# A change to a kernel

A Trainium2 kernel in raw Bass. Each change is traced through the code before it is run; then its result is given, and at the end why.

## The inputs

From the reference program:

~~~python
D_MODEL = 1024
BATCH = 1
SEQ = 256
DEPTH = 2
N_MIXERS = 2
N_RET_LAYERS = (DEPTH + 1) // 2
N_CONV_LAYERS = DEPTH // 2
RET_HEADS = D_MODEL // 256
RET_QK_DIM = D_MODEL // RET_HEADS
RET_V_DIM = 2 * D_MODEL // RET_HEADS
RET_CHUNK = 128
ROPE_BASE = 10000.0
CONV_WIDTH = 31
FF_DIM = 7 * D_MODEL // 2
N_EXPERTS = 8
TOP_K = 2
EPS = 1e-6
kernel_name = "hybrid_retention_conformer_moe"
_drawn_inputs = setup_inputs
def setup_inputs(seed: int = 0) -> dict:
    key = jax.random.key(seed)
    ks = jax.random.split(key, 20)
    f32 = jnp.float32
    D, F, E = D_MODEL, FF_DIM, N_EXPERTS
    ret_in = 2 * RET_HEADS * RET_QK_DIM + 2 * RET_HEADS * RET_V_DIM
    ret_v = RET_HEADS * RET_V_DIM
    def nrm(k, shape, fan_in):
        return jax.random.normal(k, shape, f32) * (fan_in ** -0.5)
    def gain(k, shape):
        return 1.0 + 0.02 * jax.random.normal(k, shape, f32)
    def bias(k, shape):
        return 0.02 * jax.random.normal(k, shape, f32)
    return {
        "x": jax.random.normal(ks[0], (BATCH, SEQ, D), f32),
        "positions": jnp.broadcast_to(jnp.arange(SEQ, dtype=jnp.int32)[None, :], (BATCH, SEQ)),
        "norm_mix_g": gain(ks[1], (DEPTH, D)),
        "norm_ffn_g": gain(ks[2], (DEPTH, D)),
        "final_norm_g": gain(ks[3], (D,)),
        "ret_w_in": nrm(ks[4], (N_RET_LAYERS, D, ret_in), D),
        "ret_w_out": nrm(ks[5], (N_RET_LAYERS, ret_v, D), ret_v),
        "conv_w_pw1": nrm(ks[6], (N_CONV_LAYERS, D, 2 * D), D),
        "conv_b_pw1": bias(ks[7], (N_CONV_LAYERS, 2 * D)),
        "conv_w_dw": nrm(ks[8], (N_CONV_LAYERS, CONV_WIDTH, D), CONV_WIDTH),
        "conv_b_dw": bias(ks[9], (N_CONV_LAYERS, D)),
        "conv_ln_g": gain(ks[10], (N_CONV_LAYERS, D)),
        "conv_ln_b": bias(ks[11], (N_CONV_LAYERS, D)),
        "conv_w_pw2": nrm(ks[12], (N_CONV_LAYERS, D, D), D),
        "conv_b_pw2": bias(ks[13], (N_CONV_LAYERS, D)),
        "ffn_w_gu": nrm(ks[14], (N_RET_LAYERS, D, 2 * F), D),
        "ffn_w_down": nrm(ks[15], (N_RET_LAYERS, F, D), F),
        "moe_w_router": nrm(ks[16], (N_CONV_LAYERS, D, E), D),
        "moe_w_gu": nrm(ks[17], (N_CONV_LAYERS, E, D, 2 * F), D),
        "moe_w_down": nrm(ks[18], (N_CONV_LAYERS, E, F, D), F),
    }
def setup_inputs(seed=0):
    import zlib
    import numpy as np
    out = dict(_drawn_inputs(seed))
    spreads = {}
    factors = {'final_norm_g': 9.07,
     'conv_b_pw1': 3.942,
     'conv_ln_g': 2.844,
     'conv_ln_b': 6.661,
     'conv_b_pw2': 4.827}
    for name, (base, spread) in spreads.items():
        noise = np.random.default_rng([zlib.crc32(name.encode()), seed]).standard_normal(out[name].shape)
        drawn = base * np.exp(spread * noise) if base else spread * noise
        out[name] = __import__('jax').numpy.asarray(drawn.astype(out[name].dtype))
    for name, factor in factors.items():
        out[name] = (out[name] * factor).astype(out[name].dtype)
    return out
~~~

## The kernel

This version passes the check below. Parts that the changes do not touch are left out, as marked.

~~~python
import numpy as np
import concourse.bass as bass
from concourse import mybir
from contextlib import ExitStack
SEQ, D, P = 256, 1024, 128
TILES = SEQ // P
HEADS, DQK, DV = 4, 256, 512
FF, NE = 3584, 8
TAPS = 31
EPS = 1e-6
BANK = 512
DC = D // P
RAW, SPLIT = 6, 3
# ... lines 14 to 22 left out
FULL, HALF_FULL = 1, 2
FEW, WIDE = 3, 4
MOE_BLOCKS = STEPS * STEP_BLOCKS
HALF = P // 2
VECTOR_CHUNKS = 5
QUARTER = D // 4
SOLO, MAINS, SIDE = 3, 4, 7
B_MAIN = B_MOE + SOLO * MOE_BLOCKS
S_MAIN = STEPS + SOLO * STEPS
MIXED = 8
ROUND = STEPS + 2
def trunk(nc, x, positions, norm_mix_g, norm_ffn_g, final_norm_g, ret_w_in, ret_w_out, conv_w_pw1,
# ... lines 35 to 39 left out
    with ctx:
# ... lines 41 to 57 left out
        xh, xl, xmix = xx[:, :, :, 0:P], xx[:, :, :, P:2 * P], xx[:, :, :, HALF:HALF + P]
# ... lines 59 to 61 left out
        ident, earlier, ones, iota, fold, share = (mats[:, i, :] for i in range(6))
# ... lines 63 to 87 left out
        S = at("S", [P, 2, 384], f32, r_at + 8192)
# ... lines 89 to 95 left out
        hT = at("hT", [P, 4, TILES, 2 * P], f32r, stage_at)
        hTh, hTl, hTmix = hT[:, :, :, 0:P], hT[:, :, :, P:2 * P], hT[:, :, :, HALF:HALF + P]
        sgate = at("sgate", [P, TILES, BANK], f32, stage_at + 8192)
        hid = at("hid", [P, TILES, BANK], f32, stage_at + 12288)
# ... lines 100 to 105 stand in the diff
        sq = at("sq", [P, DC, SEQ], f32, conv_at + 8192)
        unread = at("unread", [P, TILES, D], f32, conv_at + 16384)
        unread3 = at("unread3", [P, TILES, D], f32, conv_at)
        uT = at("uT", [P, DC, PAD + SEQ], f32, conv_at + 16384)
# ... lines 110 to 163 left out
        bank = [ctx.enter_context(nc.psum_tensor(f"bank{i}", [P, BANK], f32)) for i in range(8)]
# ... lines 165 to 170 left out
        pe_done = sem("pe_done")
        L = {n: sem(f"ld_{n}") for n in ("x0", "x1", "pos", "gain0", "gain1", "gain2", "gain3", "gain4", "mats", "ident",
# ... lines 173 to 201 left out
        silu_done = sem("silu_done")
        hid_done = sem("hid_done")
        hT_ps = sem("hT_ps")
        hTh_done = sem("hTh_done")
        hTl_done = sem("hTl_done")
# ... lines 207 to 288 left out
        dve_seq = sem("dve_seq")
# ... lines 290 to 309 left out
        def home(block, six=0):
# ... lines 311 to 316 left out
        def landings(block, six=0):
# ... lines 318 to 329 left out
            each = (STEPS - 1) // PARTS
            return range(part * each, (part + 1) * each)
        def absolute(block, six):
# ... lines 333 to 338 stand in the diff
            return eng.value_load(plan[0:1, 1, bass.ds(e, 1)], min_val=0, max_val=4)
        block = ctx.enter_context(nc.Block())
        @block.sync
        def _(sp):
            for t in range(TILES):
                sp.dma_start(res[:, t, :], x[0, t * P:(t + 1) * P, :]).then_inc(L[f"x{t}"], 16)
            def load(base, src, six=0):
                base, six = absolute(base, six)
                place = home(base, six)
                before = user_before(base) if isinstance(six, int) and base < B_MOE + MOE_BLOCKS else base - RAW
                if before >= 0:
                    sp.wait_ge(lo_done, before + 1 + 6 * six)
# ... lines 351 to 356 left out
                dst = ring[place][:, :].rearrange("p (c n) -> p c n", c=src.shape[1])
                sp.dma_start(dst, src).then_inc(landed_in[place], 16)
# ... lines 359 to 460 left out
        def _(pool):
# ... lines 462 to 497 left out
            def own(ins):
                seq[0] += 1
                ins.then_inc(pool_seq, 1)
                pool.wait_ge(pool_seq, seq[0])
# ... lines 502 to 511 left out
            before = route[:, 0:64].rearrange("p (a b) -> p a b", a=NE)
# ... lines 513 to 543 left out
            for h in range(2):
                nc.gpsimd.dma_start(flat[1][h * HALF:(h + 1) * HALF, :], by_slot[0:HALF, :]).then_inc(table_read, 16)
# ... lines 546 to 574 left out
        def _(act):
            seq = [0]
            def own(ins):
                seq[0] += 1
                ins.then_inc(act_seq, 1)
                act.wait_ge(act_seq, seq[0])
            act.dma_start(mats[:, 0, :], c_mats[:, 0, :]).then_inc(L["ident"], 16)
# ... lines 582 to 592 left out
            def hi(base, six=0):
                base, six = absolute(base, six)
                place = home(base, six)
                act.wait_ge(landed_in[place], 16 * landings(base, six) + 16 * six)
                if base >= SPLIT:
                    act.wait_ge(pe_done, base - SPLIT + 1 + 6 * six)
                nc.scalar.activation(whi[base % SPLIT][:, :], ring[place][:, :], ACT.Copy).then_inc(hi_done, 1)
            def xh_evac(k, tiles=range(TILES)):
                for t in tiles:
                    for q in range(2):
                        act.wait_ge(zT_done, 4 * k + 2 * t + q + 1)
                        nc.scalar.activation(xh[:, 4 * q:4 * q + 4, t, :],
                                             bank[2 * t + q][:, :].rearrange("p (c n) -> p c n", c=4),
                                             ACT.Copy).then_inc(xh_done, 1)
# ... lines 607 to 613 left out
            def vg(n):
                act.wait_ge(pe_done, 2 * n + 2)
# ... lines 616 to 621 left out
            for n in range(1, 12):
                hi(2 * n)
                hi(2 * n + 1)
                if n == 1:
                    act.wait_ge(small_ps, 1)
                    nc.scalar.activation(smallT[:, :], bank[4][:, 256:304], ACT.Copy).then_inc(small_sb, 1)
                    nc.scalar.activation(wdwT[:, :], bank[4][:, 0:248], ACT.Copy).then_inc(small_sb, 1)
# ... lines 629 to 636 left out
            for h in range(HEADS):
                act.wait_ge(qkT_done, 2 * h + 1)
                nc.scalar.activation(qT[:, 2 * h:2 * h + 2, :], bank[QKT[2 * h]][:, :].rearrange("p (c n) -> p c n", c=2),
                                     ACT.Copy).then_inc(qTc, 1)
# ... lines 641 to 646 left out
            def oTh_evac(h):
                for t in range(TILES):
                    act.wait_ge(oT_ps, 2 * h + t + 1)
                    nc.scalar.activation(oTh[:, 4 * h:4 * h + 4, t * P:(t + 1) * P],
                                         bank[6 + t][:, :].rearrange("p (c n) -> p c n", c=4), ACT.Copy).then_inc(oTh_done, 1)
# ... lines 652 to 673 left out
            def silu(s, before, tiles, scaled=False):
                act.wait_ge(pe_done, before)
                if s is not None:
                    act.wait_ge(hid_done, 2 * s)
                for t in range(tiles):
                    if scaled:
                        act.wait_ge(rstd_done, 4)
                        last = nc.scalar.activation(sgate[:, t, :], bank[t][:, :], ACT.Silu, scale=rstd[:, t:t + 1])
                    else:
                        last = nc.scalar.activation(sgate[:, t, :], bank[t][:, :], ACT.Silu)
                last.then_inc(silu_done, 2)
            def hTh_evac(s, tiles):
                act.wait_ge(hT_ps, 2 * s)
# ... lines 687 to 689 left out
                last.then_inc(hTh_done, 1)
# ... lines 691 to 724 left out
            def gate_sigmoid(q):
                act.wait_ge(pe_done, B_PW1 + 2 * q + 2)
# ... lines 727 to 765 left out
            for t in range(TILES):
                act.wait_ge(lnr_done, 1)
                nc.scalar.activation(diag[:, t, :], ident, ACT.Copy, scale=lnv[:, 1, t:t + 1]).then_inc(lnd_done, 1)
            for c in range(DC):
# ... lines 770 to 772 left out
                nc.scalar.activation(xh[:, c, :, :], y[:, c, :].rearrange("p (t n) -> p t n", t=TILES), ACT.Copy).then_inc(vh_done, 1)
# ... lines 774 to 776 left out
            for t in range(TILES):
# ... lines 778 to 780 left out
                nc.scalar.activation(hT32[:, 0:4, t * P:(t + 1) * P],
                                     bank[2 * t][:, :].rearrange("p (c n) -> p c n", c=4), ACT.Copy).then_inc(hT32_done, 1)
            squares(3, (1,))
            for t in range(TILES):
                act.wait_ge(lgT_ps, t + 1)
                nc.scalar.activation(lgT[:, t * P:(t + 1) * P], bank[4 + t][0:NE, 0:P], ACT.Copy).then_inc(lgT_done, 1)
            for t in range(TILES):
                act.wait_ge(z_done, 12 + 2 * t + 2)
                act.wait_ge(rstd_done, 6 + t + 1)
                nc.scalar.activation(z[:, t, :], z[:, t, :], ACT.Copy, scale=rstd[:, t:t + 1]).then_inc(zn_done, 1)
            hi(B_MOE + 2)
            nc.scalar.activation(identr[:, :], ident, ACT.Copy).then_inc(identr_done, 1)
# ... lines 793 to 798 left out
            def xh_gathered(e, banks=bank):
                for q in range(2):
                    act.wait_ge(gather_ps, 2 * e + q + 1)
                    nc.scalar.activation(xh[:, 4 * q:4 * q + 4, 0, :], banks[q][:, :].rearrange("p (c n) -> p c n", c=4),
                                         ACT.Copy).then_inc(xeh_done, 1)
            def xh_gathered2(n):
                act.wait_ge(gather2_ps, n + 1)
                for q in range(2):
                    last = nc.scalar.activation(xh[:, 4 * q:4 * q + 4, 1, :],
                                                bank[2 + q][:, :].rearrange("p (c n) -> p c n", c=4), ACT.Copy)
                last.then_inc(xeh2_done, 1)
            def ohT_evac(e, tiles):
                act.wait_ge(ohT_ps, e + 1)
                nc.scalar.activation(onehotT[:, 0:tiles, :],
                                     bank[6][:, 0:tiles * SEQ].rearrange("p (s n) -> p s n", s=tiles),
                                     ACT.Copy).then_inc(ohT_done, 1)
            def y_hi(used):
                act.wait_ge(pe_done, used)
                for n in range(2):
                    nc.scalar.activation(yh[:, 0, n * BANK:(n + 1) * BANK], DOWN[0][n][:, :], ACT.Copy).then_inc(yh_done, 1)
            def y_hi2(used):
                act.wait_ge(pe_done, used)
                for n in range(2):
                    last = nc.scalar.activation(yh[:, 1, n * BANK:(n + 1) * BANK], DOWN[1][n][:, :], ACT.Copy)
                last.then_inc(y2h_done, 1)
            def expert_front(e, tiles):
# ... lines 825 to 833 left out
                silu(done, B_MOE + 2 + 6 * six, tiles)
# ... lines 835 to 837 left out
            def expert_step(e, i, tiles):
# ... lines 839 to 843 left out
                silu(done + 1 + i, B_MOE + 6 + 6 * (six + i), tiles)
# ... lines 845 to 849 left out
            def gate_out(s, before):
                act.wait_ge(pe_done, before)
                act.wait_ge(hid_done, 2 * s)
                act.wait_ge(hT_ps, 2 * s)
                nc.scalar.activation(gate_in, bank[0][:, :], ACT.Copy).then_inc(silu_done, 1)
            def up_out(before):
                act.wait_ge(pe_done, before)
                nc.scalar.activation(up_in, bank[2][:, :], ACT.Copy).then_inc(hid_done, 1)
            def gate_silu(s):
                act.wait_ge(hT_ps, 2 * s + 1)
                nc.scalar.activation(gateT, bank[0][:, 0:2 * P].rearrange("p (c n) -> p c n", c=4),
                                     ACT.Silu).then_inc(silu_done, 1)
            def hidT_hi(s):
                act.wait_ge(hid_done, 2 * s)
                nc.scalar.activation(hT[:, :, 0, HALF:P], hidT, ACT.Copy).then_inc(hTh_done, 1)
            def few_front(e):
# ... lines 866 to 870 left out
                gate_out(done, B_MOE + 2 + 6 * six)
                hi(B_MOE + 4, six)
                hi(B_MOE + 5, six)
                up_out(B_MOE + 4 + 6 * six)
                gate_silu(done)
                ohT_evac(e, 1)
            def few_step(e, i):
                six, done = STEPS * e, STEPS * e + STEPS
                hi(B_MOE + 6, six + i)
                hidT_hi(done + 1 + i)
                hi(B_MOE + 7, six + i)
                hi(B_MOE + 8, six + i)
                gate_out(done + 1 + i, B_MOE + 6 + 6 * (six + i))
                hi(B_MOE + 9, six + i)
                hi(B_MOE + 10, six + i)
                up_out(B_MOE + 8 + 6 * (six + i))
                gate_silu(done + 1 + i)
                hi(B_MOE + 11, six + i)
            def few_end(e):
                hidT_hi(STEPS * e + 2 * STEPS)
            def side_gates_out(before):
                act.wait_ge(pe_done, before)
                nc.scalar.activation(side_hid[:, 1, :], SIDE_BANKS[1][:, :], ACT.Copy).then_inc(gate1_out, 1)
                nc.scalar.activation(side_hid[:, 0, :], SIDE_BANKS[0][:, :], ACT.Silu)
            def side_gate_silu(n):
                act.wait_ge(gate1_ps, n)
                nc.scalar.activation(side_hid[:, 1, :], SIDE_BANKS[1][:, :], ACT.Silu).then_inc(side_silu_done, 1)
            def side_hT_hi(n):
                act.wait_ge(side_hT_ps, n)
                for t in range(TILES):
                    last = nc.scalar.activation(side_hT[:, :, t, 0:P],
                                                SIDE_BANKS[t][:, :].rearrange("p (c n) -> p c n", c=4), ACT.Copy)
# ... lines 903 to 920 stand in the diff
                    b = B_MAIN + 4 + MIXED * k
                    hidden_hi(s + k + 1, kind)
                    hi(b + 2, six)
# ... lines 924 to 927 left out
                    gates(s + k + 1, b + 2 + 6 * six, kind)
                    if k == 1:
                        side_gate_silu(n)
                    if k == 2:
                        side_hT_hi(n)
# ... lines 933 to 939 stand in the diff
                    mixed_steps(i, w, kind)
                hidden_hi(S_MAIN + STEPS * (i + 1), kind)
            def next_main(i, kind):
                six, s = ROUND * i, S_MAIN + STEPS * (i + 1)
# ... lines 944 to 949 stand in the diff
                for j in range(2, 5):
                    hi(base + j, six)
                gates(s, base + 2 + 6 * six, kind)
                hi(base + 5, six)
# ... lines 954 to 959 stand in the diff
                for n in range(2):
                    nc.scalar.activation(yh[:, 0, n * BANK:(n + 1) * BANK], SIDE_DOWN[0][n][:, :], ACT.Copy).then_inc(yh_done, 1)
                nc.scalar.activation(yh[:, 1, :], acc[:, :], ACT.Copy).then_inc(side_yh_done, 1)
            def last_round(kind):
                i = MAINS - 1
                six, s = ROUND * i, S_MAIN + STEPS * i
# ... lines 966 to 971 left out
            def main_onehotT_out(i):
                act.wait_ge(ohT_ps, i + SOLO + 1)
                nc.scalar.activation(onehotT[:, 0, :], bank[3][:, 0:SEQ], ACT.Copy).then_inc(ohT_done, 1)
# ... lines 975 to 996 left out
            def solo_body(e, need):
                if isinstance(e, int):
                    for part in range(PARTS):
                        with act.If(need < 1):
                            part_few(e, part)
                        with act.Else():
                            with act.If(need > 1):
                                part_full(e, part, 2)
                            with act.Else():
                                part_full(e, part, 1)
                else:
# ... lines 1008 to 1012 left out
                    with act.Else():
                        with act.If(need > 1):
                            whole_full(e, 2)
                        with act.Else():
# ... lines 1017 to 1025 left out
                    y_hi2(B_MOE + MOE_BLOCKS + 6 * STEPS * e)
            solo(0)
            with act.Fori(1, SOLO) as e:
                solo(e)
# ... lines 1030 to 1045 stand in the diff
            nc.scalar.activation(side_onehotT[:, :, :], bank[4][:, :].rearrange("p (s n) -> p s n", s=2),
                                 ACT.Copy).then_inc(side_ohT_done, 1)
            act.wait_ge(side_gather_ps, 1)
            for q in range(4):
                for t, xb in enumerate((xb0, xb1)):
                    nc.scalar.activation(xb[:, 2 * q:2 * q + 2, 0:P], SIDE_ROWS[q][:, :, t, :],
                                         ACT.Copy).then_inc(side_xh_done, 1)
            with act.Fori(0, MAINS - 1) as i:
# ... lines 1054 to 1056 left out
                with act.If(need_of(act, i + SOLO) < 1):
                    main_round(i, FEW)
                with act.Else():
                    main_round(i, FULL)
# ... lines 1061 to 1066 left out
                with act.If(need_of(act, i + SOLO + 1) < 1):
                    next_main(i, FEW)
                with act.Else():
                    next_main(i, FULL)
            main_onehotT_out(MAINS - 1)
            with act.If(need_of(act, SOLO + MAINS - 1) < 1):
                last_round(FEW)
            with act.Else():
                last_round(FULL)
            act.wait_ge(pe_done, B_MOE + MOE_BLOCKS * NE)
            for n in range(2):
                nc.scalar.activation(last_yh[:, n * BANK:(n + 1) * BANK], DOWN[0][n][:, :], ACT.Copy).then_inc(yh_done, 1)
            squares(4)
        @block.vector
        def _(dve):
            seq = [0]
            def own(ins):
                seq[0] += 1
                ins.then_inc(dve_seq, 1)
                dve.wait_ge(dve_seq, seq[0])
            def lo(base, six=0):
                base, six = absolute(base, six)
                dve.wait_ge(hi_done, base + 1 + 6 * six)
                nc.vector.tensor_tensor(wlo[base % SPLIT][:, :], ring[home(base, six)][:, :],
                                        whi[base % SPLIT][:, :].bitcast(f32), ALU.subtract).then_inc(lo_done, 1)
# ... lines 1092 to 1151 left out
            def rope(n):
                dve.wait_ge(pe_done, 2 * n + 2)
                if n == 0:
                    dve.wait_ge(trig_done, 2)
                for t in range(TILES):
                    src = bank[2 * (n % 3) + t][:, :].rearrange("p (a d) -> p a d", a=4)
# ... lines 1158 to 1228 left out
            def residual(n, used, banks=DOWN):
                for t in range(TILES):
                    if t == 0:
                        dve.wait_ge(half_down, n)
                    else:
                        dve.wait_ge(pe_done, used)
# ... lines 1235 to 1258 left out
            dve.wait_ge(pe_done, B_FFN)
# ... lines 1260 to 1265 left out
            def hidden_scaled(s, used):
                dve.wait_ge(pe_done, used)
                dve.wait_ge(silu_done, 2 * s + 2)
# ... lines 1269 to 1271 left out
                last.then_inc(hid_done, 2)
            def hidden(s, used, tiles):
                dve.wait_ge(pe_done, used)
                dve.wait_ge(silu_done, 2 * s + 2)
                for t in range(tiles):
                    last = nc.vector.tensor_tensor(hid[:, t, :], bank[2 + t][:, :], sgate[:, t, :], ALU.mult)
                last.then_inc(hid_done, 2)
            def hTl_evac(s, tiles):
                dve.wait_ge(hTh_done, s)
# ... lines 1281 to 1283 left out
                last.then_inc(hTl_done, 1)
# ... lines 1285 to 1404 left out
            dve.wait_ge(pe_done, B_MOE)
# ... lines 1406 to 1420 left out
            before = route[:, 0:64].rearrange("p (a b) -> p a b", a=NE)
# ... lines 1422 to 1490 left out
            def in_order(dst, src, rows):
                picked = w64[:, :, :, :].rearrange("p i t (a b) -> p (i t) a b", a=NE)[:, 0:rows]
                own(nc.vector.tensor_tensor(picked, src.unsqueeze(2).to_broadcast([P, rows, NE, NE]),
# ... lines 1494 to 1537 left out
            def expert_front(e, tiles):
# ... lines 1539 to 1548 left out
                hidden(done, B_MOE + 4 + 6 * six, tiles)
                lo(B_MOE + 4, six)
                lo(B_MOE + 5, six)
            def expert_step(e, i, tiles):
# ... lines 1553 to 1556 left out
                hidden(done + 1 + i, B_MOE + 8 + 6 * (six + i), tiles)
# ... lines 1558 to 1561 left out
            def hidT_product(s):
                dve.wait_ge(hT_ps, 2 * s + 2)
                dve.wait_ge(silu_done, 2 * s + 2)
                nc.vector.tensor_tensor(hidT, bank[2][:, 0:2 * P].rearrange("p (c n) -> p c n", c=4), gateT,
                                        ALU.mult).then_inc(hid_done, 1)
            def hidT_lo(s):
                dve.wait_ge(hTh_done, s)
                nc.vector.tensor_tensor(hT[:, :, 0, P:P + HALF], hidT, hT[:, :, 0, HALF:P].bitcast(f32),
                                        ALU.subtract).then_inc(hTl_done, 1)
            def few_front(e):
# ... lines 1572 to 1578 left out
                hidT_product(done)
                lo(B_MOE + 5, six)
            def few_step(e, i):
# ... lines 1582 to 1588 left out
                hidT_product(done + 1 + i)
                if isinstance(i, int) and i == STEPS - 2:
                    hidT_lo(done + STEPS)
                lo(B_MOE + 11, six + i)
# ... lines 1593 to 1598 stand in the diff
                else:
                    hTl_evac(s, 1)
            def side_hidden(n, used):
                dve.wait_ge(pe_done, used)
# ... lines 1603 to 1620 left out
            def mixed_steps(i, w, kind):
                six, s, n = ROUND * i + 4 * w, S_MAIN + STEPS * i + 3 * w, 2 * i + w + 1
                for k in range(3):
                    b = B_MAIN + 4 + MIXED * k
                    if k:
                        hidden_lo(s + k + 1, kind)
                    if k == 2:
                        side_hidden(n, b + 6 * six)
                    for j in range(2, 5):
                        lo(b + j, six)
# ... lines 1631 to 1642 stand in the diff
                side_sum(n)
            def main_round(i, kind):
                hidden_lo(S_MAIN + STEPS * i + 1, kind)
                with dve.Fori(0, 2) as w:
# ... lines 1647 to 1672 stand in the diff
                    cols = slice(n * BANK, (n + 1) * BANK)
                    nc.vector.tensor_tensor(yl[:, 0, cols], SIDE_DOWN[0][n][:, :], yh[:, 0, cols].bitcast(f32),
                                            ALU.subtract).then_inc(yl_done, 1)
                dve.wait_ge(side_yh_done, 1)
                nc.vector.tensor_tensor(yl[:, 1, :], acc[:, :], yh[:, 1, :].bitcast(f32), ALU.subtract).then_inc(side_yl_done, 1)
            def last_round(kind):
                i = MAINS - 1
                six, s = ROUND * i, S_MAIN + STEPS * i
                hidden_lo(s + 1, kind)
# ... lines 1682 to 1686 left out
            def row_addresses():
                ranks = sorted4[:, 0:TILES, :]
                nc.vector.tensor_scalar(doubled[:, :, 0], sorted4[:, 2, :], HALF + 0.5, None, ALU.is_lt)
                nc.vector.tensor_scalar(doubled[:, :, 1], sorted4[:, 2, :], P + HALF + 0.5, None, ALU.is_lt)
# ... lines 1691 to 1727 left out
            def solo_body(e, need):
                if isinstance(e, int):
                    for part in range(PARTS):
                        with dve.If(need < 1):
                            part_few(e, part)
                        with dve.Else():
                            with dve.If(need > 1):
                                part_full(e, part, 2)
                            with dve.Else():
                                part_full(e, part, 1)
                else:
# ... lines 1739 to 1743 left out
                    with dve.Else():
                        with dve.If(need > 1):
                            whole_full(e, 2)
                        with dve.Else():
# ... lines 1748 to 1760 left out
            solo(0)
            with dve.Fori(1, SOLO) as e:
                solo(e)
            y_lo(SOLO)
# ... lines 1765 to 1778 stand in the diff
                    last = nc.vector.tensor_tensor(xb[:, 2 * q:2 * q + 2, P:2 * P], SIDE_ROWS[q][:, :, t, :],
                                                   xb[:, 2 * q:2 * q + 2, 0:P].bitcast(f32), ALU.subtract)
                if q % 2:
                    last.then_inc(tile1_free if q == 3 else side_xl_done, 1)
            with dve.Fori(0, MAINS - 1) as i:
                six = ROUND * i
                with dve.If(need_of(dve, i + SOLO) < 1):
                    main_round(i, FEW)
                with dve.Else():
                    main_round(i, FULL)
# ... lines 1789 to 1796 left out
                with dve.If(need_of(dve, i + SOLO + 1) < 1):
                    next_main(i, FEW)
                with dve.Else():
                    next_main(i, FULL)
            with dve.If(need_of(dve, SOLO + MAINS - 1) < 1):
                last_round(FEW)
            with dve.Else():
                last_round(FULL)
# ... lines 1805 to 1821 left out
        def _(pe):
            def columns_hi(base, dst, half, t, kind):
                for c in range(4):
                    kc, wh = 4 * half + c, whi[base % SPLIT][:, c * BANK:(c + 1) * BANK]
                    if kind == HALF_FULL:
                        nc.tensor.matmul(dst[:, :], X[t][:, kc, HALF:HALF + P], wh, start=kc == 0, stop=False)
# ... lines 1828 to 1830 left out
            def columns_lo(base, dst, half, t, kind):
                for c in range(4):
                    kc, wl = 4 * half + c, wlo[base % SPLIT][:, c * BANK:(c + 1) * BANK]
                    both = X[t][:, kc, HALF:HALF + P] if kind == HALF_FULL else X[t][:, kc, 0:P]
                    last = nc.tensor.matmul(dst[:, :], both, wl, start=False, stop=kc == DC - 1)
                return last
            def columns(base, acc, half, ready=None, tiles=TILES, six=0):
                pe.wait_ge(hi_done, base + 1 + 6 * six)
                for t in range(tiles):
                    if ready is not None:
                        pe.wait_ge(xl_done, ready + 2 * t + 2)
                    columns_hi(base, acc[t], half, t, FULL)
                    if t == 0:
                        pe.wait_ge(lo_done, base + 1 + 6 * six)
                    last = columns_lo(base, acc[t], half, t, FULL)
                last.then_inc(pe_done, 1)
            def rows(base, ah, al, first_chunk, start, stop, six=0, banks=DOWN):
# ... lines 1848 to 1865 left out
                last.then_inc(pe_done, 1)
# ... lines 1867 to 1872 left out
            def expert_gates(base, half, need, six):
                pe.wait_ge(hi_done, base + 1 + 6 * six)
                with pe.If(need < 1):
                    block_columns(base, bank[0], half, 0, HALF_FULL, six).then_inc(pe_done, 1)
                with pe.Else():
                    with pe.If(need > 1):
                        block_columns(base, bank[1], half, 1, FULL, six)
                    block_columns(base, bank[0], half, 0, FULL, six).then_inc(pe_done, 1)
            def expert_ups(base, half, need, six):
                pe.wait_ge(hi_done, base + 1 + 6 * six)
                with pe.If(need < 1):
                    block_columns(base, bank[2], half, 0, HALF_FULL, six).then_inc(pe_done, 1)
                with pe.Else():
# ... lines 1886 to 1890 left out
                    block_columns(base, bank[2], half, 0, FULL, six).then_inc(pe_done, 1)
# ... lines 1892 to 1913 left out
            def expert_rows(base, first_chunk, stop, need, six):
                pe.wait_ge(hi_done, base + 1 + 6 * six)
                with pe.If(need < 1):
                    block_rows(base, first_chunk, stop, 0, HALF_FULL, six).then_inc(pe_done, 1)
                with pe.Else():
# ... lines 1919 to 1923 left out
                    block_rows(base, first_chunk, stop, 0, FULL, six).then_inc(pe_done, 1)
# ... lines 1925 to 1939 left out
            pe.wait_ge(L["ident"], 16)
            turn(0)
            for n in range(3):
# ... lines 1943 to 1946 left out
                if n == 0:
# ... lines 1948 to 1952 left out
                    nc.tensor.transpose(bank[4][:, 256:304], small[:, :], ident[0:48, 0:48]).then_inc(small_ps, 1)
# ... lines 1954 to 2033 left out
            def chunk_turn(t, kind, banks=bank[2:4], of=hid):
                for c in range(4):
                    dst, src = banks[t][:, c * P:(c + 1) * P], of[:, t, c * P:(c + 1) * P]
# ... lines 2037 to 2041 left out
            def hT_turn(s):
                pe.wait_ge(hid_done, 2 * s + 2)
                chunk_turn(0, FULL)
                chunk_turn(1, FULL).then_inc(hT_ps, 2)
            def few_turn(dst, src, how):
                for c in range(4):
                    last = nc.tensor.matmul(dst[:, c * HALF:(c + 1) * HALF], src[:, c * P:(c + 1) * P], how[:, 0:HALF],
                                            start=True, stop=True)
                last.then_inc(hT_ps, 1)
            def gate_turn(s, how, need):
                with pe.If(need < 1):
                    pe.wait_ge(silu_done, 2 * s + 1)
                    few_turn(bank[0], gate_in, how)
            def expert_turn(s, need):
                with pe.If(need < 1):
                    pe.wait_ge(hid_done, 2 * s + 1)
                    few_turn(bank[2], up_in, fold)
                with pe.Else():
                    pe.wait_ge(hid_done, 2 * s + 2)
# ... lines 2061 to 2065 left out
                    chunk_turn(0, FULL).then_inc(hT_ps, 2)
            def ups_free(s, need):
                with pe.If(need < 1):
                    pe.wait_ge(hid_done, 2 * s)
                with pe.Else():
                    pe.wait_ge(hTl_done, s)
            def step(base, s, first=False, six=0):
                pe.wait_ge(silu_done, 2 * s)
                columns(base, bank[0:2], 0, six=six)
                columns(base + 1, bank[0:2], 1, six=six)
                pe.wait_ge(hTl_done, s)
# ... lines 2077 to 2092 left out
            pe.wait_ge(hTl_done, STEPS)
# ... lines 2094 to 2096 left out
            def channels(q, half):
# ... lines 2098 to 2117 left out
                last.then_inc(pe_done, 1)
# ... lines 2119 to 2156 left out
            for r in range(4):
# ... lines 2158 to 2177 left out
                last.then_inc(pe_done, 1)
# ... lines 2179 to 2248 left out
            def scatter_before(e):
# ... lines 2250 to 2252 left out
                with pe.Else():
                    scatter(e, 1)
            def gates_first(tile, six):
                for half in range(2):
                    columns_hi(B_MOE + half, bank[tile], half, tile, FULL)
                    last = columns_lo(B_MOE + half, bank[tile], half, tile, FULL)
                return last
            def opening_gates(e, need):
                six = STEPS * e
                for half in range(2):
# ... lines 2263 to 2265 left out
                    with pe.If(need < 1):
                        block_columns(base, bank[0], half, 0, HALF_FULL, six).then_inc(pe_done, 1)
                    with pe.Else():
                        with pe.If(need > 1):
                            block_columns(base, bank[0], half, 0, FULL, six)
                        with pe.Else():
                            block_columns(base, bank[0], half, 0, FULL, six).then_inc(pe_done, 1)
            def expert(e, need):
                six, done = STEPS * e, STEPS * e + STEPS
                pe.wait_ge(onehot_done, e + 1)
                with pe.If(need > 1):
# ... lines 2277 to 2279 left out
                    with pe.Else():
# ... lines 2281 to 2284 left out
                with pe.If(need > 1):
                    pe.wait_ge(xel2_done, wide_before(pe, e) + 1)
                    gates_first(1, six).then_inc(pe_done, 2)
                pe.wait_ge(hTl_done, done)
                expert_ups(B_MOE + 2, 0, need, six)
                expert_ups(B_MOE + 3, 1, need, six)
                gate_turn(done, fold, need)
# ... lines 2292 to 2294 left out
                with pe.Else():
# ... lines 2296 to 2303 left out
                with pe.Fori(0, STEPS - 1) as i:
                    pe.wait_ge(silu_done, 2 * (done + 1 + i))
                    expert_gates(B_MOE + 4, 0, need, six + i)
                    expert_gates(B_MOE + 5, 1, need, six + i)
                    ups_free(done + 1 + i, need)
                    expert_ups(B_MOE + 6, 0, need, six + i)
                    expert_ups(B_MOE + 7, 1, need, six + i)
                    gate_turn(done + 1 + i, fold, need)
                    pe.wait_ge(hTl_done, done + 1 + i)
# ... lines 2313 to 2315 left out
                pe.wait_ge(silu_done, 2 * (done + STEPS))
# ... lines 2317 to 2319 left out
                pe.wait_ge(hTl_done, done + STEPS)
# ... lines 2321 to 2332 left out
            def main_columns(base, dst, half, need, six):
                pe.wait_ge(hi_done, base + 1 + 6 * six)
                with pe.If(need < 1):
                    block_columns(base, dst, half, 0, HALF_FULL, six).then_inc(pe_done, 1)
                with pe.Else():
                    block_columns(base, dst, half, 0, FULL, six).then_inc(pe_done, 1)
# ... lines 2339 to 2348 stand in the diff
                    block_rows(base, first_chunk, stop, 0, HALF_FULL, six).then_inc(pe_done, 1)
                with pe.Else():
# ... lines 2351 to 2365 stand in the diff
                main_rows(base + 5, 2, False, need, six)
                main_turn(s, need)
            def side_columns(base, half, need, six):
                pe.wait_ge(hi_done, base + 1 + 6 * six)
                with pe.If(need > 2):
                    block_columns(base, SIDE_BANKS[1], half, 3, FULL, six)
                with pe.Else():
                    block_columns(base, SIDE_BANKS[1], half, 3, HALF_FULL, six)
                block_columns(base, SIDE_BANKS[0], half, 2, FULL, six).then_inc(pe_done, 1)
            def side_fold(need, n):
                pe.wait_ge(gate1_out, n)
                with pe.If(need > 2):
                    nc.tensor.matmul(SIDE_BANKS[1][:, :], ident, side_hid[:, 1, :], start=True, stop=True).then_inc(gate1_ps, 1)
                with pe.Else():
                    nc.tensor.matmul(SIDE_BANKS[1][:, :], fold, side_hid[:, 1, :], start=True, stop=True).then_inc(gate1_ps, 1)
            def side_turn(need, n):
                pe.wait_ge(side_hid_done, n)
                with pe.If(need > 2):
                    chunk_turn(1, FULL, SIDE_BANKS, side_hid)
                with pe.Else():
                    chunk_turn(1, HALF_FULL, SIDE_BANKS, side_hid)
                chunk_turn(0, FULL, SIDE_BANKS, side_hid).then_inc(side_hT_ps, 1)
            def side_rows(base, r, need, six):
                pe.wait_ge(hi_done, base + 1 + 6 * six)
                with pe.If(need > 2):
                    last = block_rows(base, 2 * r, r == 1, 1, FULL, six, SIDE_DOWN, r == 0, side_hT)
                    if r == 1:
                        last.then_inc(tile1_done, 1)
                with pe.Else():
                    last = block_rows(base, 2 * r, r == 1, 1, HALF_FULL, six, SIDE_DOWN, r == 0, side_hT)
                    if r == 1:
                        last.then_inc(tile1_done, 1)
                block_rows(base, 2 * r, False, 0, FULL, six, SIDE_DOWN, False, side_hT).then_inc(pe_done, 1)
            def mixed_steps(i, w, need, side_need, first=False):
# ... lines 2400 to 2412 stand in the diff
                    main_rows(b + 5, 2, False, need, six)
                    main_turn(s, need)
                    if k == 0:
# ... lines 2416 to 2424 left out
                    for half in range(2):
                        if k < 2:
                            side_columns(b + 6 + half, half, side_need, six)
                        else:
# ... lines 2429 to 2436 stand in the diff
                main_rows(B_MAIN + 52, 0, False, need, six)
                main_rows(B_MAIN + 53, 2, True, need, six)
                pe.wait_ge(xel_done, 2 * e + 2)
# ... lines 2440 to 2457 left out
            pe.wait_ge(hTl_done, S_MAIN)
            main_ups(B_MAIN, S_MAIN, need, 0)
# ... lines 2460 to 2464 left out
            main_turn(S_MAIN, need)
# ... lines 2466 to 2483 left out
            six, s = ROUND * (MAINS - 1), S_MAIN + STEPS * (MAINS - 1)
# ... lines 2485 to 2488 left out
            pe.wait_ge(hTl_done, s + STEPS)
# ... lines 2490 to 2499 left out
def constants():
# ... lines 2501 to 2508 left out
    mats[:, 4] = i[:, None] % HALF == i[None, :] % HALF
# ... lines 2510 to 2539 left out
~~~

## The check

Each version is built for the chip and then run in the instruction-level simulator with its race detector on. The run must end, and the outputs must be finite and agree with the reference within bounds. A version can fail by a data race, a semaphore race, a deadlock, NaN or inf, wrong values, a read of memory that it has not written, or a refusal by the build. The simulator fills memory that was never written with NaN and refuses most reads of bytes that still belong to an earlier tile.

## Change 1, to the kernel above

~~~diff
--- before.py
+++ after.py
@@ -100,6 +100,8 @@
         gate_in, up_in = sgate[:, 0, :], hid[:, 0, :]
         gateT = sgate[:, 1, 0:2 * P].rearrange("p (c n) -> p c n", c=4)
         hidT = hid[:, 1, 0:2 * P].rearrange("p (c n) -> p c n", c=4)
+        gate_sum = sgate[:, 1, 2 * P:4 * P].rearrange("p (c n) -> p c n", c=4)
+        up_sum = hid[:, 1, 2 * P:4 * P].rearrange("p (c n) -> p c n", c=4)
         conv_at = stage_at + 16384
         sig = at("sig", [P, 4, SEQ], f32, conv_at)
         y = at("y", [P, DC, SEQ], f32, z_at)
@@ -333,6 +335,13 @@
             return (block + 6 * six, 0) if isinstance(six, int) else (block, six)
         def need_of(eng, e):
             return eng.value_load(plan[0:1, 0, bass.ds(e + 1, 1)], min_val=0, max_val=3)
+        def silus(s):
+            return 3 * s - S_MAIN
+        def hids(s):
+            return 4 * s - 2 * S_MAIN
+        def halves_of(b):
+            turned = b[:, :].rearrange("p (c n) -> p c n", c=4)
+            return turned[:, :, 0:HALF], turned[:, :, HALF:P]
         def need_before(eng, e):
             return eng.value_load(plan[0:1, 0, bass.ds(e, 1)], min_val=0, max_val=3)
         def wide_before(eng, e):
@@ -903,18 +912,29 @@
                 last.then_inc(side_hTh_done, 1)
             def hidden_hi(s, kind):
                 if kind == FEW:
-                    hidT_hi(s)
+                    act.wait_ge(hid_done, hids(s))
+                    nc.scalar.activation(hT[:, :, 0, HALF:P], hidT, ACT.Copy).then_inc(hTh_done, 1)
                 else:
                     hTh_evac(s, 1)
             def gates(s, before, kind):
+                act.wait_ge(pe_done, before)
+                act.wait_ge(hid_done, hids(s))
                 if kind == FEW:
-                    gate_out(s, before)
+                    act.wait_ge(hT_ps, 2 * s)
+                    nc.scalar.activation(gate_in, bank[0][:, :], ACT.Copy).then_inc(silu_done, 1)
                 else:
-                    silu(s, before, 1)
+                    nc.scalar.activation(sgate[:, 0, :], bank[0][:, :], ACT.Silu).then_inc(silu_done, 3)
             def ups(s, before, kind):
                 if kind == FEW:
                     up_out(before)
-                    gate_silu(s)
+                    act.wait_ge(hT_ps, 2 * s + 1)
+                    nc.scalar.activation(gate_sum, halves_of(bank[0])[0], ACT.Copy).then_inc(silu_done, 1)
+            def turned(s, kind):
+                if kind == FEW:
+                    act.wait_ge(hid_done, hids(s) + 2)
+                    nc.scalar.activation(gateT, gate_sum, ACT.Silu).then_inc(silu_done, 1)
+                    act.wait_ge(hT_ps, 2 * s + 2)
+                    nc.scalar.activation(up_sum, halves_of(bank[2])[0], ACT.Copy).then_inc(hid_done, 1)
             def mixed_steps(i, w, kind):
                 six, s, n = ROUND * i + 4 * w, S_MAIN + STEPS * i + 3 * w, 2 * i + w + 1
                 for k in range(3):
@@ -933,7 +953,9 @@
                     hi(b + 5, six)
                     hi(b + 6, six)
                     ups(s + k + 1, b + 4 + 6 * six, kind)
-                    for j in range(7, 10):
+                    hi(b + 7, six)
+                    turned(s + k + 1, kind)
+                    for j in range(8, 10):
                         hi(b + j, six)
             def main_round(i, kind):
                 with act.Fori(0, 2) as w:
@@ -944,6 +966,7 @@
                 gates(s, B_MAIN + 56 + 6 * six, kind)
                 hi(B_MAIN + 59, six)
                 ups(s, B_MAIN + 58 + 6 * six, kind)
+                turned(s, kind)
             def plain_step(s, kind, six):
                 base = B_MAIN + 28
                 hidden_hi(s, kind)
@@ -954,6 +977,7 @@
                 hi(base + 6, six)
                 ups(s, base + 4 + 6 * six, kind)
                 hi(base + 7, six)
+                turned(s, kind)
             def side_y_hi():
                 act.wait_ge(side_done, 1)
                 act.wait_ge(tile1_free, 2 * MAINS)
@@ -1030,16 +1054,16 @@
             y_hi(B_MAIN)
             hi(B_MAIN + 2)
             hi(B_MAIN + 3)
+            def first_main(kind):
+                gates(S_MAIN, B_MAIN + 2, kind)
+                hi(B_MAIN + 4)
+                ups(S_MAIN, B_MAIN + 4, kind)
+                hi(B_MAIN + 5)
+                turned(S_MAIN, kind)
             with act.If(need_of(act, SOLO) < 1):
-                gate_out(S_MAIN, B_MAIN + 2)
-                hi(B_MAIN + 4)
-                hi(B_MAIN + 5)
-                up_out(B_MAIN + 4)
-                gate_silu(S_MAIN)
+                first_main(FEW)
             with act.Else():
-                silu(S_MAIN, B_MAIN + 2, 1)
-                hi(B_MAIN + 4)
-                hi(B_MAIN + 5)
+                first_main(FULL)
             act.wait_ge(ohT_ps, SOLO + 1)
             nc.scalar.activation(onehotT[:, 0, :], bank[5][:, 0:SEQ], ACT.Copy).then_inc(ohT_done, 1)
             act.wait_ge(side_ohT_ps, 1)
@@ -1593,6 +1617,23 @@
             def few_end(e):
                 if not isinstance(e, int):
                     hidT_lo(STEPS * e + 2 * STEPS)
+            def gate_fold(s, kind):
+                if kind == FEW:
+                    dve.wait_ge(silu_done, silus(s) + 2)
+                    nc.vector.tensor_tensor(gate_sum, halves_of(bank[0])[1], gate_sum, ALU.add).then_inc(hid_done, 1)
+            def up_fold(s, kind):
+                if kind == FEW:
+                    dve.wait_ge(hid_done, hids(s) + 3)
+                    own(nc.vector.tensor_tensor(up_sum, halves_of(bank[2])[1], up_sum, ALU.add))
+            def main_product(s, kind):
+                if kind == FEW:
+                    dve.wait_ge(silu_done, silus(s) + 3)
+                    nc.vector.tensor_tensor(hidT, up_sum, gateT, ALU.mult).then_inc(hid_done, 1)
+            def main_hidden(s, used, kind):
+                if kind == FULL:
+                    dve.wait_ge(pe_done, used)
+                    dve.wait_ge(silu_done, silus(s) + 3)
+                    nc.vector.tensor_tensor(hid[:, 0, :], bank[2][:, :], sgate[:, 0, :], ALU.mult).then_inc(hid_done, 4)
             def hidden_lo(s, kind):
                 if kind == FEW:
                     hidT_lo(s)
@@ -1631,12 +1672,12 @@
                     if k == 2:
                         side_hT_lo(n)
                     lo(b + 5, six)
-                    if kind == FULL:
-                        hidden(s + k + 1, b + 4 + 6 * six, 1)
+                    main_hidden(s + k + 1, b + 4 + 6 * six, kind)
                     lo(b + 6, six)
+                    gate_fold(s + k + 1, kind)
                     lo(b + 7, six)
-                    if kind == FEW:
-                        hidT_product(s + k + 1)
+                    up_fold(s + k + 1, kind)
+                    main_product(s + k + 1, kind)
                     lo(b + 8, six)
                     lo(b + 9, six)
                 hidden_lo(s + 4, kind)
@@ -1647,26 +1688,26 @@
                     mixed_steps(i, w, kind)
             def next_main(i, kind):
                 six, s = ROUND * i, S_MAIN + STEPS * (i + 1)
-                if kind == FULL:
-                    hidden(s, B_MAIN + 58 + 6 * six, 1)
+                main_hidden(s, B_MAIN + 58 + 6 * six, kind)
                 lo(B_MAIN + 58, six)
-                if kind == FEW:
-                    hidT_product(s)
+                gate_fold(s, kind)
                 lo(B_MAIN + 59, six)
+                up_fold(s, kind)
+                main_product(s, kind)
             def plain_step(s, kind, six, last=False):
                 base = B_MAIN + 28
                 for j in range(2, 6):
                     lo(base + j, six)
-                if kind == FULL:
-                    hidden(s, base + 4 + 6 * six, 1)
+                main_hidden(s, base + 4 + 6 * six, kind)
                 lo(base + 6, six)
-                if kind == FEW:
-                    hidT_product(s)
+                gate_fold(s, kind)
+                if not last:
+                    lo(base + 7, six)
+                up_fold(s, kind)
+                main_product(s, kind)
+                hidden_lo(s + 1, kind)
                 if last:
-                    hidden_lo(s + 1, kind)
-                lo(base + 7, six)
-                if not last:
-                    hidden_lo(s + 1, kind)
+                    lo(base + 7, six)
             def side_y_lo():
                 for n in range(2):
                     dve.wait_ge(yh_done, 2 * SIDE + n + 1)
@@ -1765,14 +1806,17 @@
             lo(B_MAIN + 2)
             lo(B_MAIN + 3)
             accumulate(SOLO)
+            def first_main(kind):
+                main_hidden(S_MAIN, B_MAIN + 4, kind)
+                lo(B_MAIN + 4)
+                gate_fold(S_MAIN, kind)
+                lo(B_MAIN + 5)
+                up_fold(S_MAIN, kind)
+                main_product(S_MAIN, kind)
             with dve.If(need_of(dve, SOLO) < 1):
-                lo(B_MAIN + 4)
-                hidT_product(S_MAIN)
-                lo(B_MAIN + 5)
+                first_main(FEW)
             with dve.Else():
-                hidden(S_MAIN, B_MAIN + 4, 1)
-                lo(B_MAIN + 4)
-                lo(B_MAIN + 5)
+                first_main(FULL)
             for q in range(4):
                 dve.wait_ge(side_xh_done, 2 * q + 2)
                 for t, xb in enumerate((xb0, xb1)):
@@ -2339,10 +2383,21 @@
             def main_gates(base, need, six):
                 main_columns(base, bank[0], 0, need, six)
                 main_columns(base + 1, bank[0], 1, need, six)
+            def plain_turn(dst, src):
+                for c in range(4):
+                    last = nc.tensor.transpose(dst[:, c * P:(c + 1) * P], src[:, c * P:(c + 1) * P], ident)
+                last.then_inc(hT_ps, 1)
+            def main_ups_free(s, need):
+                with pe.If(need < 1):
+                    pe.wait_ge(hid_done, hids(s))
+                with pe.Else():
+                    pe.wait_ge(hTl_done, s)
             def main_ups(base, s, need, six):
                 main_columns(base + 2, bank[2], 0, need, six)
                 main_columns(base + 3, bank[2], 1, need, six)
-                gate_turn(s, fold, need)
+                with pe.If(need < 1):
+                    pe.wait_ge(silu_done, silus(s) + 1)
+                    plain_turn(bank[0], gate_in)
             def main_rows(base, first_chunk, stop, need, six):
                 pe.wait_ge(hi_done, base + 1 + 6 * six)
                 with pe.If(need < 1):
@@ -2351,15 +2406,15 @@
                     block_rows(base, first_chunk, stop, 0, FULL, six).then_inc(pe_done, 1)
             def main_turn(s, need):
                 with pe.If(need < 1):
-                    pe.wait_ge(hid_done, 2 * s + 1)
-                    few_turn(bank[2], up_in, fold)
+                    pe.wait_ge(hid_done, hids(s) + 1)
+                    plain_turn(bank[2], up_in)
                 with pe.Else():
-                    pe.wait_ge(hid_done, 2 * s + 2)
+                    pe.wait_ge(hid_done, hids(s) + 4)
                     chunk_turn(0, FULL).then_inc(hT_ps, 2)
             def main_step(base, s, need, six):
-                pe.wait_ge(silu_done, 2 * s)
+                pe.wait_ge(silu_done, silus(s))
                 main_gates(base, need, six)
-                ups_free(s, need)
+                main_ups_free(s, need)
                 main_ups(base, s, need, six)
                 pe.wait_ge(hTl_done, s)
                 main_rows(base + 4, 0, False, need, six)
@@ -2400,13 +2455,13 @@
                 six, n = ROUND * i + 4 * w, 2 * i + w + 1
                 for k in range(3):
                     b, s = B_MAIN + 4 + MIXED * k, S_MAIN + STEPS * i + 3 * w + k + 1
-                    pe.wait_ge(silu_done, 2 * s)
+                    pe.wait_ge(silu_done, silus(s))
                     main_gates(b, need, six)
                     if k == 1:
                         side_fold(side_need, n)
                     if k == 2:
                         side_turn(side_need, n)
-                    ups_free(s, need)
+                    main_ups_free(s, need)
                     main_ups(b, s, need, six)
                     pe.wait_ge(hTl_done, s)
                     main_rows(b + 4, 0, False, need, six)
@@ -2429,8 +2484,8 @@
                             side_rows(b + 6 + half, half, side_need, six)
             def next_main(i, need):
                 six, s, e = ROUND * i, S_MAIN + STEPS * (i + 1), i + SOLO + 1
-                pe.wait_ge(silu_done, 2 * s)
-                ups_free(s, need)
+                pe.wait_ge(silu_done, silus(s))
+                main_ups_free(s, need)
                 pe.wait_ge(rows_in, 16 * e)
                 turn_rows(0, ROWS_MAIN, gather_ps).then_inc(gather_ps, 1)
                 pe.wait_ge(hTl_done, s)
~~~

### Trace

1. The hunks, in order.
- Views: `gate_sum` = columns 256..511 of `sgate[:, 1]`, `up_sum` = the same columns of `hid[:, 1]`, each [128, 4, 64] f32.
- Helpers: `silus(s) = 3s - S_MAIN`, `hids(s) = 4s - 2*S_MAIN`, and `halves_of(b)`, giving columns 0..63 and 64..127 of each 128 in a bank.
- Scalar: `hidden_hi`, `gates`, `ups` recount `silu_done`/`hid_done`; `turned` is new; `mixed_steps`, `next_main`, `plain_step` and `first_main` call it.
- Vector: `gate_fold`, `up_fold`, `main_product`, `main_hidden` replace `hidT_product`/`hidden` for the mains; some `lo` calls move.
- Tensor: `plain_turn` (identity transposes into banks 0 and 2) replaces `few_turn` with `fold`; `main_ups_free` and the waits are recounted.

2. Do the counts join the solos to the mains? At s = S_MAIN both formulas give 2*S_MAIN, the old count. A FEW step adds to `silu_done` 1 (`gate_in`), 1 (`gate_sum`), 1 (`gateT`), or 3. It adds to `hid_done` 1 (`up_out`), 1 (`gate_fold`), 1 (`up_sum`), 1 (`main_product`), or 4. A FULL step adds `then_inc(silu_done, 3)` and `then_inc(hid_done, 4)`. `hT_ps` gains 1 + 1, or 2. The slopes are 3, 4 and 2, so they agree.

3. Can two increments of `hid_done` swap? PE waits `hids(s) + 1` before reading `up_in`. The Vector increment in `gate_fold` follows `silus(s) + 2`, raised by the `gate_sum` activation, which is behind `up_out` on the Scalar queue. The Trainium skill states that ScalarE is strict FIFO; completion order is a further matter, but this kernel already signals only the `last` of several activations in `silu`, which rests on it. The later increments each wait for the preceding count (`hids(s)+2`, `hids(s)+3`, then the product). No swap is shown.

4. PSUM banks. Bank 0: Scalar copies `gate_in`, `silus+1` lets PE transpose, `hT_ps` 2s+1 lets Scalar read the first halves, `silus+2` lets Vector read the second halves, `hids+2` lets Scalar form `gateT`, and `silus(s+1)` lets PE write again. Bank 2 likewise: `hids+1`, `hT_ps` 2s+2, `hids+3`, then `main_product` raises the count to `hids(s+1)`, which `main_ups_free` awaits. Every reader is finished before the next writer.

5. Values and operands. The old matmul by `fold` gave rows k and k+64 summed. The new transpose puts them in columns n and n+64 of each group, and the two halves are added. The meaning is the same. Each add takes one PSUM input and one SBUF input, which is legal on VectorE. The new views hold 256 columns each and lie inside their tensors; whether another tensor shares those bytes is in omitted lines.

6. Moved `lo` calls. In `mixed_steps` Vector does `lo(b+7)` before `up_fold`; Scalar does `hi(b+7)` before `turned`. That `hi` needs block b+4 finished on PE, whose rows need only `hTl_done` s from the previous hidden. In the last `plain_step`, `lo(base+7)` goes behind `hidden_lo`, and `hi(base+7)` is already issued before `turned`. No cycle arises here.

7. How is `up_fold` ordered before `main_product`, both on Vector? `up_fold` writes `up_sum` through `own(...)`, and `main_product` reads it. The other wait, `silu_done >= silus(s) + 3`, comes from Scalar's `gateT`, which depends on `gate_fold` but not on `up_fold`. So the order rests on `own` alone.

8. `own` in the Vector block is:
`seq[0] += 1`, `ins.then_inc(dve_seq, 1)`, `dve.wait_ge(dve_seq, seq[0])`.
`seq[0]` is a Python number, advanced once per traced line, while `dve_seq` advances once per executed instruction. The new call stands inside `dve.If` branches, inside `with dve.Fori(0, 2) as w` and inside `with dve.Fori(0, MAINS - 1) as i`. No printed line rebases the number by w or i.

9. Take N as the count before `first_main`, with main 0 FEW. `first_main` waits N+1, and that holds. In `main_round`, k = 0, 1, 2 are traced with waits N+2, N+3, N+4. Trip i=0, w=0: counts reach N+2, N+3, N+4, each awaited properly. Trip i=0, w=1: the count already stands at N+4, and the k=0 wait is still for N+2, so it passes at once. The k=1 and k=2 waits pass likewise. `main_product` may then read `up_sum` before `up_fold` has written it. The Trainium skill states that the Vector engine's DRAIN does not make a same-engine read-after-write safe without a semaphore. That is an unordered pair of accesses.

10. Take instead main 0 FULL. The traced FEW code still raised `seq[0]` by 1 + 3, but nothing executed. If main 1 is FEW, `next_main` waits for N+5 while the increment just made gives N+1; Vector waits for ever. So a FULL main followed by a FEW one hangs.

11. Which case do the inputs bring? 256 tokens with top 2 give 512 rows over 8 experts, a mean of 64, and FEW appears to mean at most 64 rows (the `HALF + 0.5` test). The side expert always runs a whole tile plus another, so it seems to be a large one; mains have at most one tile. The mains therefore look like the smaller experts, and main 0 being FEW is the likelier case. The ordering lines are left out, so this is not certain.

12. Weighing: the semaphore formulas, banks and arithmetic hold. The fault is the static `own` count inside runtime loops and branches. With main 0 FEW, the second w trip gives an unordered write and read of `up_sum`, met before any later wait; with main 0 FULL and a later FEW main a hang comes first. The forecast is a data race on `up_sum`, with deadlock as the second candidate.

Verdict before the run: it fails with a data race (chance of passing: 6 in 100).

### Result

The version failed with a data race.

~~~text
RaceCondition: Single-core race (core 0)
READ(hid_97) without proper synchronization with prior op WRITE(hid_97) which is DVE instruction #780, but this READ is only synchronized with DVE instructions through #778.
Prior Instruction I-6114 : DVE TensorTensor wait:S[hid_done]>=R[DVE_tmp_6111] out=[dt.float32@hid_97_set+768:[[1024, 128], [1, 256]]] in=[dt.float32@bank2_set+64:[[512, 128], [128, 4], [1, 64]], dt.float32@hid_97_set+768:[[1024, 128], [1, 256]]] op=AluOpType.add  update:S[dve_seq]++1
Current Instruction I-6119 : DVE TensorTensor wait:S[silu_done]>=R[DVE_tmp_6116] out=[dt.float32@hid_97_set+512:[[1024, 128], [1, 256]]] in=[dt.float32@hid_97_set+768:[[1024, 128], [1, 256]], dt.float32@sgate_96_set+512:[[1024, 128], [1, 256]]] op=AluOpType.mult  update:S[hid_done]++1
  F
~~~

## Trying a fix

Step 9 found it: I-6114 is `up_fold` (#780), I-6119 `main_product`, the bytes `up_sum` at hid_97+768. `gateT`'s count reaches only #778, and `own` passes early. A repair needs a wait on a count that follows s, or an explicit drain; `hid_done` has such a count, and leaving `own` also cures step 10's hang.

~~~diff
--- before.py
+++ after.py
@@ -339,5 +339,5 @@
             return 3 * s - S_MAIN
         def hids(s):
-            return 4 * s - 2 * S_MAIN
+            return 5 * s - 3 * S_MAIN
         def halves_of(b):
             turned = b[:, :].rearrange("p (c n) -> p c n", c=4)
@@ -1625,8 +1625,9 @@
                 if kind == FEW:
                     dve.wait_ge(hid_done, hids(s) + 3)
-                    own(nc.vector.tensor_tensor(up_sum, halves_of(bank[2])[1], up_sum, ALU.add))
+                    nc.vector.tensor_tensor(up_sum, halves_of(bank[2])[1], up_sum, ALU.add).then_inc(hid_done, 1)
             def main_product(s, kind):
                 if kind == FEW:
                     dve.wait_ge(silu_done, silus(s) + 3)
+                    dve.wait_ge(hid_done, hids(s) + 4)
                     nc.vector.tensor_tensor(hidT, up_sum, gateT, ALU.mult).then_inc(hid_done, 1)
             def main_hidden(s, used, kind):
@@ -1634,5 +1635,5 @@
                     dve.wait_ge(pe_done, used)
                     dve.wait_ge(silu_done, silus(s) + 3)
-                    nc.vector.tensor_tensor(hid[:, 0, :], bank[2][:, :], sgate[:, 0, :], ALU.mult).then_inc(hid_done, 4)
+                    nc.vector.tensor_tensor(hid[:, 0, :], bank[2][:, :], sgate[:, 0, :], ALU.mult).then_inc(hid_done, 5)
             def hidden_lo(s, kind):
                 if kind == FEW:
@@ -2410,5 +2411,5 @@
                     plain_turn(bank[2], up_in)
                 with pe.Else():
-                    pe.wait_ge(hid_done, hids(s) + 4)
+                    pe.wait_ge(hid_done, hids(s) + 5)
                     chunk_turn(0, FULL).then_inc(hT_ps, 2)
             def main_step(base, s, need, six):
~~~

Each FEW step now adds five to `hid_done`, each FULL step five, and `hids(S_MAIN)` stays 2*S_MAIN. `main_product` waits for `hids(s) + 4`, which only `up_fold` completes in every trip; its own increment makes `hids(s + 1)`. The waits at +1, +2 and +3 keep their meaning. The remaining risks are a left-out wait on `hid_done` and a later fault, in `next_main` or `last_round`, that the race stopped the run from reaching. Passing is likely. Chance of passing: 84 in 100.

The patched version passed the check.

The run confirms that the runtime count orders the product after the fold and that the rest of the run ends clean in the simulator; the patched version was not run on a chip. The patch cures the fault, adds only the order needed and gives up no part of the change. No run tested step 10's hang.

## Why change 1 failed

The rule is the Trainium skill's: the DRAIN does not make a same-engine read-after-write safe without a semaphore. A chip may therefore be exposed, though this exact shape is not among those measured.

Before the change, `hidT_product` was one instruction reading PSUM and `gateT`, with no `up_sum`, and its waits, `2 * s + 2`, followed the runtime `s`.

The trace in hindsight. Steps 7 to 9 decided it, by the cause the message shows. Step 6 is false in "whose rows need only `hTl_done` s": `main_rows` also has `pe.wait_ge(hi_done, base + 1 + 6 * six)`, and `main_ups` ahead of it waits for `silus(s) + 1` in the FEW case. The verdict did not depend on it. Step 10's last sentence, "So a FULL main followed by a FEW one hangs", is too general: by its count the hang needs main 0 FULL. With main 0 FEW, `first_main` and the six folds of its round bring the count to N+7, so a FEW main after a later FULL one finds the wait for N+5 already met and is exposed to the race instead.

Step 11 guessed which mains are FEW; the race shows that at least one FEW path ran, and by step 10's count that main 0 is likely FEW, since otherwise the hang would have come first. Step 10's hang (N+1 reached, N+5 awaited) was not run, and assumes no `own` in the left-out lines between. The patched version lacks it, since its fold no longer uses `own`.

To carry over. When a call that counts its semaphore in a Python variable is added inside a runtime loop or branch, compare traced calls with executed increments on the second trip and on the branch not taken.
